# A change to a kernel

A Trainium2 kernel in raw Bass. Each change is traced through the code before it is run; then its result is given, and at the end why.

## The inputs

From the reference program:

~~~python
D_MODEL = 1024
BATCH = 1
SEQ = 256
DEPTH = 2
CTX_LEN = 256
GRID_W = 64
Q_BLOCK = 128
ROPE_THETA = 10000.0
EPS = 1e-6
MLA_HEADS = 6
MLA_Q_RANK = 256
MLA_KV_RANK = 128
MLA_NOPE = 64
MLA_ROPE = 32
MLA_V = 64
MLA_WIDTH = MLA_HEADS * MLA_V
GQA_HEADS = 6
GQA_KV_HEADS = 2
GQA_HEAD_DIM = 64
GQA_WIDTH = GQA_HEADS * GQA_HEAD_DIM
CONV_CH = 256
CONV_K = 31
MIX_WIDTH = MLA_WIDTH + GQA_WIDTH + CONV_CH
L_MLA_KV = 0
L_MLA_KR = L_MLA_KV + MLA_KV_RANK
L_GQA_K = L_MLA_KR + MLA_ROPE
L_GQA_V = L_GQA_K + GQA_KV_HEADS * GQA_HEAD_DIM
KV_COLS = L_GQA_V + GQA_KV_HEADS * GQA_HEAD_DIM
OFF_MLA_Q = 0
OFF_KV = OFF_MLA_Q + MLA_Q_RANK
OFF_GQA_Q = OFF_KV + KV_COLS
OFF_CONV = OFF_GQA_Q + GQA_WIDTH
OFF_GATE = OFF_CONV + 2 * CONV_CH
IN_COLS = OFF_GATE + MIX_WIDTH
N_MIXERS = 3
DA_HEADS = 8
DA_HEAD_DIM = 64
DA_V_DIM = 2 * DA_HEAD_DIM
ROPE_F = DA_HEAD_DIM // 4
FN_GROUPS = 8
FN_GROUP_DIM = D_MODEL // FN_GROUPS
HY_ORDER = 2
HY_EMB = 33
HY_BANDS = (HY_EMB - 1) // 2
def setup_inputs(seed=0):
    out = dict(first_inputs(seed))
    for name, value in second_inputs(seed + 1).items():
        if name != "x":
            out[name + "_2"] = value
    return out
def setup_inputs(seed=0):
    import zlib
    import numpy as np
    out = dict(_drawn_inputs(seed))
    spreads = {}
    factors = {'ctx': 3.001,
     'norm_w': 5.288,
     'b_mod': 4.539,
     'mla_q_norm': 7.526,
     'mla_kv_norm': 8.0,
     'gqa_q_norm': 8.0,
     'gqa_k_norm': 8.0,
     'conv_dw_b': 8.0,
     'conv_ln_w': 8.0,
     'conv_ln_b': 8.0,
     'conv_pw_b': 8.0,
     'norm1_g_2': 8.0,
     'norm2_g_2': 3.69,
     'attn_lq1_2': 5.543,
     'attn_lk1_2': 8.0,
     'attn_subln_g_2': 8.0,
     'fnet_b_o_2': 7.095,
     'final_g_2': 2.839}
    for name, (base, spread) in spreads.items():
        noise = np.random.default_rng([zlib.crc32(name.encode()), seed]).standard_normal(out[name].shape)
        drawn = base * np.exp(spread * noise) if base else spread * noise
        out[name] = __import__('jax').numpy.asarray(drawn.astype(out[name].dtype))
    for name, factor in factors.items():
        out[name] = (out[name] * factor).astype(out[name].dtype)
    return out
~~~

## The kernel

This version passes the check below. Parts that the changes do not touch are left out, as marked.

~~~python
from contextlib import ExitStack
import math
import numpy as np
import concourse.bass as bass
from concourse import mybir
F32 = mybir.dt.float32
I32 = mybir.dt.int32
U32 = mybir.dt.uint32
ALU = mybir.AluOpType
ACT = mybir.ActivationFunctionType
AX_X = mybir.AxisListType.X
P = 128
D = 1024
KT = D // P
LAT = 256
TOK = 512
EPS = 1e-6
GRID_W = 64
THETA = 10000.0
MLA_HEADS, NOPE, ROPE, MLA_V, Q_RANK = 6, 64, 32, 64, 256
QK = NOPE + ROPE
GQA_D = 64
CONV_CH, CONV_K = 256, 31
# ... lines 24 to 27 left out
DA_HEADS = 8
# ... lines 29 to 36 left out
RING = 4
MOE_RING = 7
FF_CHUNKS = D_FF // 512
R_NORM, R_N1, R_N2, R_FB, R_FINAL, R_FINAL2, R_C, R_BMOD, R_ADA, R_ALL = 0, 2, 4, 6, 7, 8, 9, 13, 19, 31
# ... lines 41 to 47 stand in the diff
    t[:, T_ONES:T_ONES + P] = 1.0
    i = np.arange(P)
    t[:, T_BONES:T_BONES + P] = (i[:, None] // 64 == i[None, :] // 64)
    def rotation(n, half):
        r = np.zeros((n, n), np.float32)
        for m in range(n):
            if m % (2 * half) < half:
                r[m + half, m] = -1.0
# ... lines 56 to 72 left out
    t[:, T_DFT:T_DFT + P], t[:, T_DFT + P:T_DFT + 2 * P] = np.cos(a), np.sin(a)
# ... lines 74 to 76 left out
    for h in range(2):
        t[:, T_DFTC + h * LAT:T_DFTC + (h + 1) * LAT] = norm * np.cos(b[h * P:(h + 1) * P])
        t[:, T_DFTS + h * LAT:T_DFTS + (h + 1) * LAT] = -norm * np.sin(b[h * P:(h + 1) * P])
    t[:, T_IOTA:T_IOTA + 256] = np.arange(256)
    t[:, T_UPPER:T_UPPER + P] = (i[:, None] < i[None, :])
# ... lines 82 to 87 stand in the diff
        self.g = 0
    def next(self):
        b, n = self.g % 8, self.g // 8
        self.g += 1
        return b, n
    def skip(self, n):
        self.g += n
def weight_chunks(a):
    def cols(w, c0, c1):
# ... lines 97 to 121 left out
def build(nc, a, table, out, dumps=None):
    chunks = weight_chunks(a)
    index = {}
    for i, (name, _) in enumerate(chunks):
        index.setdefault(name, []).append(i)
    landed_at, total = [], [0] * RING
    for i, (_, parts) in enumerate(chunks):
# ... lines 129 to 131 left out
    with ExitStack() as ctx:
        def sb(name, shape, dt=F32):
            return ctx.enter_context(nc.sbuf_tensor(name, shape, dt))
        def sem(name):
            return ctx.enter_context(nc.semaphore(name))
        ring = sb("ring", [P, RING * SLOT])
        X = sb("X", [P, KT, TOK])
        H = sb("H", [P, KT, TOK])
        tab = sb("tab", [P, T_ALL])
        vec = sb("vec", [P, KT, 32])
        svec = sb("svec", [P, 32])
        taps = sb("taps", [P, 2, 2 * CONV_K])
# ... lines 144 to 150 stand in the diff
        lprod = sb("lprod", [64, 2])
# ... lines 152 to 158 stand in the diff
        rinv = sb("rinv", [P, 2, 2])
        S_SCRATCH = 21400
        scratch = sb("scratch", [P, S_SCRATCH])
        def view(off, *shape):
# ... lines 163 to 181 left out
        SQ = view(10752, 7, TOK)
# ... lines 183 to 185 left out
        PR = view(17016, 2, 2, TOK)
# ... lines 187 to 193 left out
        Q2 = view(0, DA_HEADS, TOK)
# ... lines 195 to 231 left out
        bank = [ctx.enter_context(nc.psum_tensor(f"bank{b}", [P, 512], F32)) for b in range(8)]
        ident = tab[:, T_ID:T_ID + P]
        ones = tab[:, T_ONES:T_ONES + P]
        bones = tab[:, T_BONES:T_BONES + P]
# ... lines 236 to 239 left out
        bank_ready = [sem(f"bank_ready{b}") for b in range(8)]
        bank_taken = [sem(f"bank_taken{b}") for b in range(8)]
        pass_ready = [sem(f"pass_ready{b}") for b in range(8)]
        pass_taken = [sem(f"pass_taken{b}") for b in range(8)]
        weights_landed = [sem(f"weights_landed{s}") for s in range(MOE_RING)]
        weights_used = [sem(f"weights_used{s}") for s in range(MOE_RING)]
        table_landed = sem("table_landed")
        vectors_landed = sem("vectors_landed")
        x_landed = sem("x_landed")
        ctx2_landed = sem("ctx2_landed")
        cleared = sem("cleared")
        pads_clear = sem("pads_clear")
        act_chain = sem("act_chain")
        dve_chain = sem("dve_chain")
# ... lines 254 to 270 stand in the diff
        expdiff_ready = sem("expdiff_ready")
        mask_ready = sem("mask_ready")
        sel_ready = sem("sel_ready")
        list_ready = sem("list_ready")
        pick_ready = sem("pick_ready")
        moe_added = sem("moe_added")
        final_scaled = sem("final_scaled")
        stored = sem("stored")
        block = ctx.enter_context(nc.Block())
        def queries(l):
            return TOK if l == 0 else LAT
# ... lines 282 to 301 left out
        def unit1(l, u):
            per = 4 if l == 0 else 2
            stream = u % per // 2
            return u // per, stream, u % 2, (TOK, LAT)[stream]
        def norm_params(i):
            return [(TOK, 0, 1, 0, R_NORM), (TOK, 1, 1, 0, R_NORM + 1), (LAT, None, None, None, R_FINAL),
                    (TOK, 2, 1, 0, R_N1), (LAT, 2, 4, 3, R_N2), (LAT, 3, 1, 0, R_N1 + 1),
# ... lines 309 to 314 stand in the diff
                order.append(("w1", i))
                order.append(("w3", i))
                if i:
                    order.append(("w2", i - 1))
# ... lines 319 to 354 left out
        def _(sp):
# ... lines 356 to 381 left out
        def _(pool):
            nc.gpsimd.memset(UP_FLAT, 0.0).then_inc(pads_clear, 1)
            for l in range(2):
                pool.wait_ge(rope_ready, 8 * l + 4)
                for h in range(MLA_HEADS):
                    last = nc.gpsimd.tensor_copy(KM[64:96, h, :], KR[64:96, :])
                last.then_inc(keys_ready, 1)
        @block.tensor
        def _(pe):
# ... lines 391 to 397 stand in the diff
                    m.then_inc(weights_used[release.pop(0)], 1)
                return m
            def start():
                b, n = t.next()
                if n:
                    pe.wait_ge(bank_taken[b], n)
                return b, n
            def group(parts, out_of):
                b, _ = start()
                for i, (w, x_) in enumerate(parts):
                    m = product(out_of(bank[b]), w, x_, i == 0, i == len(parts) - 1)
                m.then_inc(bank_ready[b], 1)
            def chunk(name, k=KT, width=512, off=0):
                i = taken_chunks[0]
                assert chunks[i][0] == name, (chunks[i][0], name)
                taken_chunks[0] += 1
                pe.wait_ge(weights_landed[i % RING], landed_at[i])
                s0 = (i % RING) * SLOT
                return i % RING, ring[:, s0:s0 + k * width].rearrange("p (k n) -> p k n", k=k)
            def transposes(parts):
                b, _ = start()
                for dst, src, n in parts(bank[b]):
                    m = nc.tensor.transpose(dst, src, ident[0:n, 0:n])
                m.then_inc(bank_ready[b], 1)
            def mod_first(m, c):
                s, w = chunk(f"mod{m}.{c}")
                b, _ = start()
# ... lines 425 to 428 left out
                last.then_inc(bank_ready[b], 1)
# ... lines 430 to 432 left out
            def mod_pair(what, mc):
# ... lines 434 to 438 left out
                else:
                    rb, rn = row_turn[mc]
                    b, _ = start()
                    pe.wait_ge(bank_taken[rb], rn + 1)
                    for j in range(4):
                        last = nc.tensor.matmul(bank[b][:, 2 * j:2 * j + 2], modrow[:, c % 2, P * j:P * j + P],
                                                tab[:, T_SEL:T_SEL + 2], start=True, stop=True)
# ... lines 446 to 456 stand in the diff
                pe.wait_ge(h_ready, counts["h"])
            def columns(w, c0, width, rhs, out_of=None):
                group([(w[:, k, c0:c0 + width], rhs(k)) for k in range(w.shape[1])],
                      out_of or (lambda bk: bk[0:width, 0:rhs(0).shape[-1]]))
            def layer1(l):
                nq = queries(l)
                def hq(k):
                    return H[:, k, 0:nq]
# ... lines 465 to 475 left out
                b, _ = start()
# ... lines 477 to 480 left out
                last.then_inc(bank_ready[b], 1)
                release.append(s)
                s, w = chunk("in.gq", width=C_CONV - C_GQ)
                for j in range(3):
                    columns(w, P * j, P, hq)
                release.append(s)
                s, w = chunk("in.conv")
                for c in range(2):
                    columns(w, CONV_CH + P * c, P, hq)
# ... lines 490 to 509 stand in the diff
                    group([(wuq[:, j, QK * h:QK * h + QK], CQ[:, j, 0:nq]) for j in range(2)],
                          lambda bk: bk[0:QK, 0:nq])
                    group([(wukv[:, P * h:P * h + NOPE], CKV)], lambda bk: bk[0:NOPE, :])
                vcols = wukv.rearrange("p (h d) -> p h d", h=MLA_HEADS)[:, :, NOPE:NOPE + MLA_V]
                for tt in range(4):
                    group([(CKV[:, P * tt:P * tt + P], vcols)],
                          lambda bk: bk[:, 0:MLA_HEADS * MLA_V].rearrange("p (h d) -> p h d", h=MLA_HEADS))
                v_turn = t.g - 1
                release.append(s)
                for hp in range(3):
                    g = up_turns[2 * hp + 1]
                    pe.wait_ge(bank_taken[g % 8], g // 8 + 1)
# ... lines 522 to 533 stand in the diff
                pe.wait_ge(bank_taken[g % 8], g // 8 + 1)
                pe.wait_ge(bank_taken[v_turn % 8], v_turn // 8 + 1)
                for what, u in attention_steps((24, 12)[l], FILL[l]):
                    if what.startswith("mod"):
                        mod_pair(what, u)
                        continue
                    if what == "scale":
# ... lines 541 to 543 left out
                    if what == "scores":
                        for i in range(2):
                            b, _ = start()
# ... lines 547 to 554 left out
                            m.then_inc(bank_ready[b], 1)
                    else:
# ... lines 557 to 563 left out
                        if qt == 1:
                            b, _ = start()
                            for rb, rn in turns:
                                pe.wait_ge(bank_taken[rb], rn + 1)
                            for k in range(nk):
                                kt = k0 // P + k
                                for i in range(2):
# ... lines 571 to 573 left out
                                    else:
                                        kv = (h - MLA_HEADS) // 3
                                        v = VG[:, kt, GQA_D * kv:GQA_D * kv + GQA_D]
                                    last = product(bank[b][64 * i:64 * i + 64, 0:LAT], v, PT[:, i, k, :],
                                                   k == 0, k == nk - 1)
                            last.then_inc(bank_ready[b], 1)
# ... lines 580 to 586 stand in the diff
                    group([(pw[:, j, P * c:P * c + P], CONV[:, j, 0:nq]) for j in range(2)], lambda bk: bk[:, 0:nq])
                g = t.g - 1
                release.append(s)
                pe_mix_wait = (g % 8, g // 8 + 1)
                for c in range(2):
                    s, w = chunk(f"out{c}")
# ... lines 593 to 637 left out
            for h in range(2 * DA_HEADS):
                src = Q2 if h < DA_HEADS else K2
                rb, rn = q_turns[h]
                pe.wait_ge(bank_taken[rb], rn + 1)
# ... lines 642 to 644 left out
            pe.wait_ge(rope_ready, 16 + 2 * DA_HEADS)
            for vb, vn in v_turns:
                pe.wait_ge(bank_taken[vb], vn + 1)
            for what, u in attention_steps(2 * DA_HEADS, FILL[2]):
                if what.startswith("mod"):
                    mod_pair(what, u)
                elif what == "scores":
                    h, qt = u // 2, u % 2
                    for i in range(2):
                        b, _ = start()
                        r = slice(64 * i, 64 * i + 64)
                        product(bank[b][:, :], Q2[r, h, P * qt:P * qt + P], K2[r, h, :], True, True)\
                            .then_inc(bank_ready[b], 1)
                elif what == "values":
                    h, qt = u // 2, u % 2
                    pe.wait_ge(prob_ready, 36 + u + 1)
                    rb, rn = t.g % 8, t.g // 8
                    transposes(lambda bk: [(bk[:, P * k:P * k + P], PR2[:, u % 2, 0, P * k:P * k + P], P)
                                           for k in range(4)])
                    if qt == 1:
                        b, _ = start()
                        pe.wait_ge(bank_taken[rb], rn + 1)
                        for k in range(4):
                            last = product(bank[b][:, 0:LAT], V2[:, k, P * h:P * h + P], PT2[:, k, :], k == 0, k == 3)
# ... lines 669 to 678 stand in the diff
                    columns(w, P * j, P, lambda k: H[:, k, 0:LAT])
                release.append(s)
            norm(4)
            h_tiles()
            for c in range(FF_CHUNKS):
                s1, w1 = chunk(f"w1.{c}")
                s3, w3 = chunk(f"w3.{c}")
                for j in range(4):
                    columns(w1, P * j, P, lambda k: H[:, k, 0:LAT])
# ... lines 688 to 699 left out
            for g in range(KT):
                f_turns.append((t.g % 8, t.g // 8))
                b, _ = start()
# ... lines 703 to 705 left out
                last.then_inc(bank_ready[b], 1)
# ... lines 707 to 732 left out
            b, _ = start()
            nc.tensor.matmul(bank[b][0:1, 0:OVER], tab[0:EXPERTS, T_PART:T_PART + 1], SELR[0:EXPERTS, :],
                             start=True, stop=True)
            nc.tensor.matmul(bank[b][0:1, 3:4], tab[0:EXPERTS, T_ONES:T_ONES + 1], OVR[0:EXPERTS, :],
                             start=True, stop=True).then_inc(bank_ready[b], 1)
            for i in range(4):
                tt, half = i // 2, i % 2
# ... lines 740 to 747 left out
            with pe.Fori(0, passes) as j:
                order = moe_order()
                at = {c: i for i, c in enumerate(order)}
# ... lines 751 to 756 left out
                for half in range(2):
                    pe.wait_ge(pass_taken[5 + half], j * 2 + 1)
# ... lines 759 to 763 left out
                    last.then_inc(pass_ready[5 + half], 1)
# ... lines 765 to 770 left out
                for i in range(FF_CHUNKS + 1):
# ... lines 772 to 791 left out
                    if i:
# ... lines 793 to 797 left out
                        for q in range(4):
                            for half in range(2):
# ... lines 800 to 802 left out
                                if i == FF_CHUNKS and q == 3:
                                    last.then_inc(pass_ready[3 + half], 1)
                        release.append(s)
                pe.wait_ge(pass_taken[3], j + 2)
                pe.wait_ge(pass_taken[4], j + 2)
                for n, (b, per, use) in enumerate(((5, 2, 2), (6, 2, 2), (7, 2, 2), (2, 8, 8))):
                    pe.wait_ge(pass_taken[b], j * per + use)
                    for kk in range(2):
                        f = P * (2 * n + kk)
                        last = product(bank[b][:, LAT * kk:LAT * kk + LAT], YS[:, f:f + P], PGT, True, True)
                        if release and kk == 0:
# ... lines 814 to 822 stand in the diff
        @block.scalar
# ... lines 824 to 831 stand in the diff
                act.wait_ge(act_chain, chained[0])
            act.dma_start(tab[:, :], table).then_inc(table_landed, 16)
            for dst, src in small_loads:
                act.dma_start(dst, src).then_inc(vectors_landed, 16)
            def take(func, dst, src, b, n, **kw):
                act.wait_ge(bank_ready[b], n + 1)
                nc.scalar.activation(dst, src, func, **kw).then_inc(bank_taken[b], 1)
            def copy_and_square(dst, dsq, src, b, n):
                act.wait_ge(bank_ready[b], n + 1)
                nc.scalar.activation(dst, src, ACT.Copy)
                nc.scalar.activation(dsq, src, ACT.Square).then_inc(bank_taken[b], 1)
            def mod_step(what, mc):
# ... lines 844 to 873 stand in the diff
                    last.then_inc(h_ready, 1)
            def x_tiles():
                return [t.next() for _ in range(KT)]
            def layer1(l):
                nq = queries(l)
                for dst, j, w in ((CQ[:, 0, 0:nq], 0, nq), (CQ[:, 1, 0:nq], 1, nq), (CKV, 2, TOK)):
                    b, n = t.next()
                    copy_and_square(dst, SQ[:, j, 0:w], bank[b][:, 0:w], b, n)
                b, n = t.next()
# ... lines 883 to 885 left out
                b, n = t.next()
                take(ACT.Copy, VG, bank[b][:, :].rearrange("p (t d) -> p t d", t=4), b, n)
                for j in range(3):
                    b, n = t.next()
                    copy_and_square(QG[:, j, 0:nq], SQ[:, 4 + j, 0:nq], bank[b][:, 0:nq], b, n)
                for c in range(2):
                    b, n = t.next()
                    if c:
# ... lines 894 to 902 stand in the diff
                    b, n = t.next()
                    take(ACT.Copy, QM[0:QK, h, 0:nq], bank[b][0:QK, 0:nq], b, n)
                    b, n = t.next()
                    take(ACT.Copy, KM[0:NOPE, h, :], bank[b][0:NOPE, :], b, n)
                t.skip(4 + 3 + 1 + 1 + 3)
                waiting = []
                def exps(u, turns):
                    _, _, _, keys = unit1(l, u)
                    act.wait_ge(max_ready, 24 * l + u + 1)
                    for i, (b, n) in enumerate(turns):
                        nc.scalar.activation(PR[:, u % 2, i, 0:keys], bank[b][:, 0:keys], ACT.Exp,
                                             scale=QK ** -0.5 if unit1(l, u)[0] < 3 else GQA_D ** -0.5,
                                             bias=nbias[:, u % 2, i:i + 1], accum_out=rsum[:, u % 2, i:i + 1])\
                            .then_inc(bank_taken[b], 1)
                for what, u in attention_steps((24, 12)[l], FILL[l]):
# ... lines 918 to 923 left out
                    if what == "scores":
                        waiting.append((u, [t.next(), t.next()]))
                        if u < 2:
                            exps(*waiting.pop())
                    else:
# ... lines 929 to 931 left out
                        take(ACT.Copy, PT[:, 1, 0:nk, P * qt:P * qt + P],
                             bank[b][:, 0:keys].rearrange("p (k q) -> p k q", k=nk), b, n)
                        if qt == 1:
                            t.skip(1)
                        if waiting:
                            exps(*waiting.pop())
                b, n = t.next()
                act.wait_ge(bank_taken[b], n + 1)
# ... lines 940 to 947 stand in the diff
                last.then_inc(conv_act, 1)
                t.skip(2)
                return x_tiles()
            vector_turn = t.next()
            t.skip(1)
# ... lines 953 to 966 left out
            act.wait_ge(bank_ready[x[0][0]], x[0][1] + 1)
# ... lines 968 to 985 left out
            def exps2(u, turns):
                act.wait_ge(max_ready, 36 + u + 1)
                for i, (b, n) in enumerate(turns):
                    nc.scalar.activation(PR2[:, u % 2, i, :], bank[b][:, :], ACT.Exp, scale=GQA_D ** -0.5,
                                         bias=nbias[:, u % 2, i:i + 1], accum_out=rsum[:, u % 2, i:i + 1])\
                        .then_inc(bank_taken[b], 1)
            for what, u in attention_steps(2 * DA_HEADS, FILL[2]):
                if what.startswith("mod"):
                    mod_step(what, u)
                elif what == "scores":
                    waiting.append((u, [t.next(), t.next()]))
                    if u < 2:
                        exps2(*waiting.pop())
                elif what == "values":
                    h, qt = u // 2, u % 2
                    b, n = t.next()
                    take(ACT.Copy, PT2[:, :, P * qt:P * qt + P],
                         bank[b][:, :].rearrange("p (k q) -> p k q", k=4), b, n)
                    if qt == 1:
                        ob, on = t.next()
                    if waiting:
# ... lines 1007 to 1014 stand in the diff
                b, n = t.next()
                if i >= 2:
                    act.wait_ge(bank_taken[used[i - 2][0]], used[i - 2][1] + 1)
                take(ACT.Silu, SI2[:, i % 2, :], bank[b][:, 0:LAT], b, n)
                used.append(t.next())
            norm(5, x_tiles())
            for g in range(KT):
                b, n = t.next()
# ... lines 1023 to 1031 left out
            nc.scalar.activation(EXD, DIF, ACT.Exp).then_inc(expdiff_ready, 1)
# ... lines 1033 to 1066 left out
        def _(dve):
# ... lines 1068 to 1070 left out
            counts = {"roots": 0, "rope": 0}
            mod_last = {}
            def link(ins):
                chained[0] += 1
                ins.then_inc(dve_chain, 1)
                dve.wait_ge(dve_chain, chained[0])
            def ready():
                b, n = t.next()
                dve.wait_ge(bank_ready[b], n + 1)
                return b, n
            def written(b, n):
                dve.wait_ge(bank_taken[b], n + 1)
            def bcast(x_, shape, axis):
                return x_.unsqueeze(axis).broadcast_to(shape)
            def mod_step(what, mc):
                if what == "mod first":
                    t.skip(1)
                    return
                m, c = mc
                b, n = ready()
                part, k0 = c // 2, 4 * (c % 2)
                r = R_BMOD + 3 * m + part if m < 2 else R_ADA + 6 * (m - 2) + part
# ... lines 1093 to 1103 stand in the diff
                    written(*mod_last[m])
                    for s, _, _ in streams(n_tok):
# ... lines 1106 to 1112 stand in the diff
                    for s, t0, t1 in streams(n_tok):
                        col = vec[:, k, r:r + 1] if m is None else scale_col[:, k, s:s + 1]
# ... lines 1115 to 1126 stand in the diff
                    b, n = ready()
                    if x_written:
                        written(*x_written[k])
                    for s, t0, t1 in streams(n_tok):
                        last = v.scalar_tensor_tensor(X[:, k, t0:t1], bank[b][:, t0:t1],
                                                      mod[m][:, KT * part + k, s:s + 1], X[:, k, t0:t1],
                                                      ALU.mult, ALU.add)
# ... lines 1134 to 1136 left out
            def rotate(x_, rotated, c_, s_, tmp_, b):
                if counts["rope"]:
                    dve.wait_ge(rope_ready, counts["rope"])
                counts["rope"] += 1
                v.tensor_tensor(tmp_, rotated, s_, ALU.mult).then_inc(bank_taken[b], 1)
                link(v.tensor_tensor(x_, x_, c_, ALU.mult))
                return v.tensor_tensor(x_, x_, tmp_, ALU.add)
            def row_max(u, turns, keys, scale):
                for i, (b, n) in enumerate(turns):
                    dve.wait_ge(bank_ready[b], n + 1)
                    last = v.tensor_reduce(nmax[:, u % 2, i:i + 1], bank[b][:, 0:keys], AX_X, ALU.max, negate=True)
                link(last)
                v.tensor_scalar(nbias[:, u % 2, :], nmax[:, u % 2, :], scale, None, ALU.mult).then_inc(max_ready, 1)
            def layer1(l, x_written):
                nq = queries(l)
                ns = nq // LAT
                t.skip(9)
                for c in range(2):
                    gb, gn = t.next()
                    b, n = ready()
                    dve.wait_ge(bank_taken[gb], gn + 1)
                    if c == 0:
                        dve.wait_ge(pads_clear, 1)
                    v.tensor_tensor(UP[:, c, 0:ns, PAD:PAD + LAT],
                                    bank[b][:, 0:nq].rearrange("p (s t) -> p s t", s=ns),
# ... lines 1162 to 1180 stand in the diff
                r32 = [32, 2, LAT]
                for hp in range(3):
                    b, n = ready()
                    rotate(QM[64:96, 2 * hp:2 * hp + 2, 0:LAT], bank[b][64:96, :].rearrange("p (h q) -> p h q", h=2),
                           bcast(cos32, r32, 1), bcast(sin32, r32, 1),
                           ROTS[64:96, :].rearrange("p (h q) -> p h q", h=2), b).then_inc(rope_ready, 1)
                b, n = ready()
# ... lines 1188 to 1211 left out
                conv = tap_steps()
# ... lines 1213 to 1215 left out
                for what, u in attention_steps(units, FILL[l]):
# ... lines 1217 to 1236 left out
                    else:
# ... lines 1238 to 1242 left out
                        if qt == 1:
                            b, n = ready()
                            t0 = LAT * stream
                            v.tensor_tensor(H[:, pair, t0:t0 + LAT], bank[b][:, 0:LAT], GATE[:, pair, t0:t0 + LAT],
                                            ALU.mult).then_inc(bank_taken[b], 1)
                b, n = ready()
                dve.wait_ge(conv_ready, l + 1)
                for c in range(2):
                    last = v.scalar_tensor_tensor(CONV[:, c, 0:nq], bank[b][:, 0:nq], -1.0 / CONV_CH, CONV[:, c, 0:nq],
# ... lines 1252 to 1270 stand in the diff
            b, n = ready()
            v.tensor_copy(vec[:, :, 0:R_ALL], bank[b][:, 0:256].rearrange("p (k r) -> p k r", k=KT)[:, :, 0:R_ALL])\
                .then_inc(bank_taken[b], 1)
            b, n = ready()
            v.tensor_copy(svec[:, 0:S_ALL], bank[b][:, 0:S_ALL])
            v.tensor_copy(taps[:, :, :], bank[b][:, 32:32 + 124].rearrange("p (c k) -> p c k", c=2))\
                .then_inc(bank_taken[b], 1)
            written(b, n)
# ... lines 1279 to 1294 left out
            for k in range(KT):
                b, n = ready()
                v.tensor_copy(X[:, k, LAT:TOK], bank[b][:, 0:LAT]).then_inc(bank_taken[b], 1)
# ... lines 1298 to 1315 left out
            for what, u in attention_steps(2 * DA_HEADS, FILL[2]):
# ... lines 1317 to 1321 left out
                elif what == "scale":
# ... lines 1323 to 1325 left out
                    link(v.reciprocal(rinv[:, s, :], rsum[:, s, :]))
                    link(v.tensor_tensor(rinv[:, s, 1:2], rinv[:, s, 1:2], nlam[:, :], ALU.mult))
                    link(v.tensor_scalar(PR2[:, s, 1, :], PR2[:, s, 1, :], rinv[:, s, 1:2], None, ALU.mult))
                    v.scalar_tensor_tensor(PR2[:, s, 0, :], PR2[:, s, 0, :], rinv[:, s, 0:1], PR2[:, s, 1, :],
# ... lines 1330 to 1339 stand in the diff
                sb_, sn = t.next()
                b, n = ready()
                dve.wait_ge(bank_taken[sb_], sn + 1)
                v.tensor_tensor(HID[:, i, :], SI2[:, i % 2, :], bank[b][:, 0:LAT], ALU.mult).then_inc(bank_taken[b], 1)
# ... lines 1344 to 1358 left out
            for g in range(KT):
                if g % 2:
                    b, n = ready()
                    v.tensor_copy(H[:, g, 0:LAT], bank[b][:, 0:LAT]).then_inc(bank_taken[b], 1)
# ... lines 1363 to 1381 left out
            v.tensor_tensor(MASK, OH1, OH2, ALU.add).then_inc(mask_ready, 1)
# ... lines 1383 to 1405 left out
            v.tensor_scalar(SELR[0:EXPERTS, :], iota[0:EXPERTS, 0:OVER], RNK[0:EXPERTS, :], OVR[0:EXPERTS, :],
                            ALU.is_equal, ALU.mult).then_inc(sel_ready, 1)
# ... lines 1408 to 1419 left out
            with dve.Fori(0, passes) as j:
# ... lines 1421 to 1432 left out
                for i in range(FF_CHUNKS):
# ... lines 1434 to 1437 left out
                    v.tensor_tensor(HI, SIL, bank[1][:, :], ALU.mult).then_inc(pass_taken[1], 1)
# ... lines 1439 to 1480 left out
~~~

## The check

Each version is built for the chip and then run in the instruction-level simulator with its race detector on. The run must end, and the outputs must be finite and agree with the reference within bounds. A version can fail by a data race, a semaphore race, a deadlock, NaN or inf, wrong values, a read of memory that it has not written, or a refusal by the build. The simulator fills memory that was never written with NaN and refuses most reads of bytes that still belong to an earlier tile.

## Change 1, to the kernel above

~~~diff
--- before.py
+++ after.py
@@ -41,7 +41,7 @@
 S_MQ, S_MKV, S_GQ, S_GK, S_DWB, S_LNW, S_LNB, S_PWB, S_SUB, S_ALL = 0, 4, 6, 8, 10, 14, 18, 22, 26, 27
 T_ID, T_ONES, T_BONES, T_ROT, T_ROT32 = 0, 128, 256, 384, 512
 T_COS, T_SIN, T_COS32, T_SIN32 = 544, 800, 1056, 1312
-T_DFT, T_DFTC, T_DFTS, T_IOTA, T_UPPER, T_SEL, T_PART, T_ALL = 1568, 1824, 2336, 2848, 3104, 3232, 3234, 3236
+T_DFT, T_DFTC, T_DFTS, T_IOTA, T_UPPER, T_SEL, T_PART, T_RED, T_ALL = 1568, 1824, 2336, 2848, 3104, 3232, 3234, 3235, 3240
 def constant_table():
     t = np.zeros((P, T_ALL), np.float32)
     t[:, T_ID:T_ID + P] = np.eye(P)
@@ -82,6 +82,8 @@
     t[:, T_SEL] = i % 32 == 0
     t[:, T_SEL + 1] = i % 32 == 1
     t[:, T_PART] = i
+    t[:, T_RED], t[:, T_RED + 1], t[:, T_RED + 2] = 1 / D, 1 / Q_RANK, 1 / P
+    t[:64, T_RED + 3] = t[64:, T_RED + 4] = 1 / GQA_D
     return t
 class Turns:
     def __init__(self):
@@ -144,7 +146,7 @@
         mod = [sb(f"mod{m}", [P, (24, 24, 48, 48)[m], 2]) for m in range(4)]
         cond = sb("cond", [P, 2, KT, 32])
         modrow = sb("modrow", [P, 2, 512])
-        rstd = sb("rstd", [P, 2, TOK])
+        root = sb("root", [P, 4, 48])
         scale_col = sb("scale_col", [P, KT, 2])
         router = sb("router", [P, KT, EXPERTS])
         lqk = sb("lqk", [64, 4])
@@ -152,7 +154,6 @@
         lexp = sb("lexp", [P, 2])
         nlam = sb("nlam", [P, 1])
         subg = sb("subg", [P, 1])
-        eps_col = sb("eps_col", [P, 1])
         nmax = sb("nmax", [P, 2, 2])
         nbias = sb("nbias", [P, 2, 2])
         rsum = sb("rsum", [P, 2, 2])
@@ -254,17 +255,16 @@
         pool_chain = sem("pool_chain")
         cond_ready = sem("cond_ready")
         squares_ready = sem("squares_ready")
-        rstd_ready = sem("rstd_ready")
+        seed_ready = sem("seed_ready")
+        root_ready = sem("root_ready")
         scaled_ready = sem("scaled_ready")
         h_ready = sem("h_ready")
-        normed = sem("normed")
         rope_ready = sem("rope_ready")
         keys_ready = sem("keys_ready")
         max_ready = sem("max_ready")
         prob_ready = sem("prob_ready")
         conv_ready = sem("conv_ready")
         conv_sq = sem("conv_sq")
-        convn_ready = sem("convn_ready")
         conv_act = sem("conv_act")
         lam_in = sem("lam_in")
         diff_ready = sem("diff_ready")
@@ -309,6 +309,19 @@
                     (LAT, 3, 4, 3, R_N2 + 1), (LAT, None, None, None, R_FINAL2)][i]
         def squares(i):
             return view(10752 if i < 5 else 12288, KT, TOK)
+        def layer_specs(l):
+            nq = queries(l)
+            return [([SQ[:, 0, 0:nq], SQ[:, 1, 0:nq]], 1, 1, nq), ([SQ[:, 2, :]], 2, 1, TOK),
+                    ([SQ[:, 3, :]], 3, 2, TOK)] + [([SQ[:, 4 + j, 0:nq]], 3, 2, nq) for j in range(3)]
+        def conv_specs(l):
+            return [([PR[:, 0, c, 0:queries(l)] for c in range(2)], 1, 1, queries(l))]
+        DA_SPECS = [([Q2[:, h, 0:LAT]], 2, 1, LAT) for h in range(DA_HEADS)]
+        def spec_columns(specs):
+            at, c = [], 0
+            for _, _, nb, n in specs:
+                at.append(c)
+                c += nb * (n // P)
+            return at, c
         def moe_order():
             order = []
             for i in range(FF_CHUNKS):
@@ -391,7 +404,7 @@
             t = Turns()
             taken_chunks = [0]
             release = []
-            counts = {"h": 0, "squares": 0, "normed": 0, "conv": 0}
+            counts = {"h": 0, "squares": 0, "roots": 0}
             def product(out_, w, x_, first, last):
                 m = nc.tensor.matmul(out_, w, x_, start=first, stop=last)
                 if release and not last:
@@ -446,11 +459,32 @@
                     last.then_inc(bank_ready[b], 1)
             def norm(i):
                 n_tok, m = norm_params(i)[:2]
-                b, _ = start()
+                banks = [start()[0] for _ in range(n_tok // P)]
                 for k in range(KT):
                     counts["squares"] += 1
                     pe.wait_ge(squares_ready, counts["squares"])
-                    last = product(bank[b][:, 0:n_tok], ones, squares(i)[:, k, 0:n_tok], k == 0, k == KT - 1)
+                    for tt, b in enumerate(banks):
+                        last = product(bank[b][:, 0:1], squares(i)[:, k, P * tt:P * tt + P],
+                                       tab[:, T_RED:T_RED + 1], k == 0, k == KT - 1)
+                        if k == KT - 1:
+                            last.then_inc(bank_ready[b], 1)
+                spread_roots([(None, 0, 1, n_tok)])
+            def spread_roots(specs):
+                counts["roots"] += 1
+                pe.wait_ge(root_ready, counts["roots"])
+                for c0, (_, _, nb, n) in zip(spec_columns(specs)[0], specs):
+                    b, _ = start()
+                    for tt in range(n // P):
+                        r = root[:, 3, c0 + nb * tt:c0 + nb * tt + nb].unsqueeze(2).broadcast_to([P, nb, P // nb])
+                        last = nc.tensor.matmul(bank[b][:, P * tt:P * tt + P], r, ident, start=True, stop=True)
+                    last.then_inc(bank_ready[b], 1)
+            def sums_of_squares(specs):
+                b, _ = start()
+                for c0, (tiles, red, nb, n) in zip(spec_columns(specs)[0], specs):
+                    for tt in range(n // P):
+                        for k, sq in enumerate(tiles):
+                            last = product(bank[b][:, c0 + nb * tt:c0 + nb * tt + nb], sq[:, P * tt:P * tt + P],
+                                           tab[:, T_RED + red:T_RED + red + nb], k == 0, k == len(tiles) - 1)
                 last.then_inc(bank_ready[b], 1)
             def h_tiles():
                 counts["h"] += KT
@@ -490,20 +524,23 @@
                     columns(w, P * c, P, hq)
                 release.append(s)
                 sq_wait(l, 9)
-                group([(ones, SQ[:, j, 0:nq]) for j in range(2)], lambda bk: bk[:, 0:nq])
-                group([(ones, SQ[:, 2, :])], lambda bk: bk[:, :])
-                group([(bones, SQ[:, 3, :])], lambda bk: bk[:, :])
-                for j in range(3):
-                    group([(bones, SQ[:, 4 + j, 0:nq])], lambda bk: bk[:, 0:nq])
-                for c in range(2):
-                    s, w = chunk(f"in.g{c}")
-                    for j in range(4):
-                        columns(w, P * j, P, hq)
-                    release.append(s)
+                sums_of_squares(layer_specs(l))
+                s, w = chunk("in.g0")
+                for j in range(4):
+                    columns(w, P * j, P, hq)
+                release.append(s)
+                g_scale = t.g
+                spread_roots(layer_specs(l))
+                scaled = [((g_scale + i) % 8, (g_scale + i) // 8 + 1) for i in range(6)]
+                s, w = chunk("in.g1")
+                for j in range(4):
+                    columns(w, P * j, P, hq)
+                release.append(s)
                 s, w = chunk("small", k=1, width=SLOT)
                 wuq = w[:, 0, 0:2 * UQ_COLS].rearrange("p (k n) -> p k n", k=2)
                 wukv = w[:, 0, 2 * UQ_COLS:2 * UQ_COLS + UKV_COLS]
-                pe.wait_ge(normed, counts["normed"] + 2)
+                for i in range(2):
+                    pe.wait_ge(bank_taken[scaled[i][0]], scaled[i][1])
                 up_turns = []
                 for h in range(MLA_HEADS):
                     up_turns.append(t.g)
@@ -522,12 +559,11 @@
                     group([(rot32, QM[64:96, 2 * hp:2 * hp + 2, 0:LAT])],
                           lambda bk: bk[64:96, :].rearrange("p (h q) -> p h q", h=2))
                 group([(rot32, KR[64:96, 0:LAT])], lambda bk: bk[64:96, 0:LAT])
-                pe.wait_ge(normed, counts["normed"] + 3)
+                for i in range(2, 6):
+                    pe.wait_ge(bank_taken[scaled[i][0]], scaled[i][1])
                 group([(rot, KG[:, 0, 0:LAT])], lambda bk: bk[:, 0:LAT])
                 for j in range(3):
-                    pe.wait_ge(normed, counts["normed"] + 4 + j)
                     group([(rot, QG[:, j, 0:LAT])], lambda bk: bk[:, 0:LAT])
-                counts["normed"] += 6
                 pe.wait_ge(rope_ready, 8 * (l + 1))
                 pe.wait_ge(keys_ready, l + 1)
                 g = up_turns[-1] + 1
@@ -580,7 +616,8 @@
                 pe.wait_ge(conv_ready, l + 1)
                 group([(ones, CONV[:, c, 0:nq]) for c in range(2)], lambda bk: bk[:, 0:nq])
                 pe.wait_ge(conv_sq, l + 1)
-                group([(ones, PR[:, 0, c, 0:nq]) for c in range(2)], lambda bk: bk[:, 0:nq])
+                sums_of_squares(conv_specs(l))
+                spread_roots(conv_specs(l))
                 pe.wait_ge(conv_act, l + 1)
                 s, pw = chunk("pw", k=2, width=CONV_CH)
                 for c in range(2):
@@ -669,10 +706,10 @@
                         last.then_inc(bank_ready[b], 1)
                         o_turn = (b, (t.g - 1) // 8)
             pe.wait_ge(bank_taken[o_turn[0]], o_turn[1] + 1)
-            for h in range(DA_HEADS):
-                group([(ones, Q2[:, h, 0:LAT])], lambda bk: bk[:, 0:LAT])
-            counts["normed"] += DA_HEADS
-            pe.wait_ge(normed, counts["normed"])
+            sums_of_squares(DA_SPECS)
+            spread_roots(DA_SPECS)
+            for g in range(t.g - DA_HEADS, t.g):
+                pe.wait_ge(bank_taken[g % 8], g // 8 + 1)
             for c in range(2):
                 s, w = chunk(f"wo{c}")
                 for j in range(4):
@@ -814,9 +851,13 @@
                             last.then_inc(weights_used[release.pop(0)], 1)
                     last.then_inc(pass_ready[b], 1)
             norm(7)
+            scaled_turn = t.g - 1
             for i in range(4):
                 tt, half = i // 2, i % 2
-                pe.wait_ge(final_scaled, 4 * half + 4)
+                if half == 0:
+                    pe.wait_ge(final_scaled, 4)
+                else:
+                    pe.wait_ge(bank_taken[scaled_turn % 8], scaled_turn // 8 + 1)
                 transposes(lambda bk: [(bk[:, P * k:P * k + P], H[:, 4 * half + k, P * tt:P * tt + P], P)
                                        for k in range(4)])
             turn_log["pe"] = t.g
@@ -824,8 +865,7 @@
         def _(act):
             t = Turns()
             chained = [0]
-            counts = {"scaled": 0, "roots": 0, "normed": 0}
-            root_users = []
+            counts = {"scaled": 0}
             def link(ins):
                 chained[0] += 1
                 ins.then_inc(act_chain, 1)
@@ -844,30 +884,29 @@
                 b, n = t.next()
                 if what == "mod first":
                     take(ACT.Copy, modrow[:, mc[1] % 2, :], bank[b][:, :], b, n)
-            def root(scale, n_tok, head=False):
-                i = len(root_users)
-                if i >= 2 and root_users[i - 2]:
-                    act.wait_ge(normed, root_users[i - 2])
-                if head:
-                    counts["normed"] += 1
-                root_users.append(counts["normed"] if head else None)
-                b, n = t.next()
-                r = rstd[:, i % 2, 0:n_tok]
-                take(ACT.Ln, r, bank[b][:, 0:n_tok], b, n, scale=scale, bias=eps_col[:, 0:1])
+            def seed(columns):
+                b, n = (t.g - 1) % 8, (t.g - 1) // 8
                 act.wait_ge(bank_taken[b], n + 1)
-                nc.scalar.activation(r, r, ACT.Exp, scale=-0.5).then_inc(rstd_ready, 1)
+                link(nc.scalar.activation(root[:, 1, 0:columns], root[:, 0, 0:columns], ACT.Ln))
+                nc.scalar.activation(root[:, 1, 0:columns], root[:, 1, 0:columns], ACT.Exp, scale=-0.5)\
+                    .then_inc(seed_ready, 1)
             def norm(i, written):
                 n_tok, m, _, shift, _ = norm_params(i)
                 for k in range(KT):
                     if written:
                         act.wait_ge(bank_taken[written[k][0]], written[k][1] + 1)
                     nc.scalar.activation(squares(i)[:, k, 0:n_tok], X[:, k, 0:n_tok], ACT.Square).then_inc(squares_ready, 1)
-                root(1.0 / D, n_tok)
+                t.skip(n_tok // P)
+                seed(n_tok // P)
+                rb, rn = t.next()
                 if m is None:
                     return
                 for k in range(KT):
-                    counts["scaled"] += 1
-                    act.wait_ge(scaled_ready, counts["scaled"])
+                    if k < KT - 1:
+                        counts["scaled"] += 1
+                        act.wait_ge(scaled_ready, counts["scaled"])
+                    else:
+                        act.wait_ge(bank_taken[rb], rn + 1)
                     for s, t0, t1 in streams(n_tok):
                         last = nc.scalar.activation(H[:, k, t0:t1], H[:, k, t0:t1], ACT.Identity,
                                                     bias=mod[m][:, shift * KT + k, s:s + 1])
@@ -894,9 +933,11 @@
                         act.wait_ge(bank_taken[vb], vn + 1)
                     take(ACT.Sigmoid, SIG[:, 0:nq], bank[b][:, 0:nq], b, n)
                     vb, vn = t.next()
-                for scale, w in [(1 / Q_RANK, nq), (1 / P, TOK), (1 / GQA_D, TOK)] + [(1 / GQA_D, nq)] * 3:
-                    root(scale, w, head=True)
+                t.skip(1)
+                seed(spec_columns(layer_specs(l))[1])
                 for j in range(KT):
+                    if j == 4:
+                        t.skip(6)
                     b, n = t.next()
                     take(ACT.Silu, GATE[:, j, 0:nq], bank[b][:, 0:nq], b, n)
                 for h in range(MLA_HEADS):
@@ -940,8 +981,10 @@
                 for c in range(2):
                     last = nc.scalar.activation(PR[:, 0, c, 0:nq], CONV[:, c, 0:nq], ACT.Square)
                 last.then_inc(conv_sq, 1)
-                root(1 / CONV_CH, nq)
-                act.wait_ge(convn_ready, l + 1)
+                t.skip(1)
+                seed(spec_columns(conv_specs(l))[1])
+                t.skip(1)
+                act.wait_ge(bank_taken[(t.g - 1) % 8], (t.g - 1) // 8 + 1)
                 for c in range(2):
                     last = nc.scalar.activation(CONV[:, c, 0:nq], CONV[:, c, 0:nq], ACT.Silu,
                                                 bias=svec[:, S_LNB + 2 * l + c:S_LNB + 2 * l + c + 1])
@@ -1007,8 +1050,9 @@
                         exps2(*waiting.pop())
                     if qt == 1:
                         copy_and_square(H[:, h, 0:LAT], Q2[:, h, 0:LAT], bank[ob][:, 0:LAT], ob, on)
-            for h in range(DA_HEADS):
-                root(1 / P, LAT, head=True)
+            t.skip(1)
+            seed(spec_columns(DA_SPECS)[1])
+            t.skip(DA_HEADS)
             norm(4, x_tiles())
             used = []
             for i in range(FF_TILES):
@@ -1093,11 +1137,20 @@
                 v.tensor_tensor(mod[m][:, 4 * c:4 * c + 4, :], bank[b][:, 0:8].rearrange("p (k s) -> p k s", k=4),
                                 bcast(vec[:, k0:k0 + 4, r], [P, 4, 2], 2), ALU.add).then_inc(bank_taken[b], 1)
                 mod_last[m] = (b, n)
-            def root():
-                t.skip(1)
+            def squares_in(columns, per_bank):
+                for c in range(0, columns, per_bank):
+                    b, n = ready()
+                    v.tensor_scalar(root[:, 0, c:c + per_bank], bank[b][:, 0:per_bank], EPS, None, ALU.add)\
+                        .then_inc(bank_taken[b], 1)
+                written(b, n)
+            def newton(columns):
+                m, y, p_, r = (root[:, i, 0:columns] for i in range(4))
                 counts["roots"] += 1
-                dve.wait_ge(rstd_ready, counts["roots"])
-                return rstd[:, (counts["roots"] - 1) % 2, :]
+                dve.wait_ge(seed_ready, counts["roots"])
+                link(v.tensor_tensor(p_, y, y, ALU.mult))
+                link(v.tensor_tensor(p_, p_, m, ALU.mult))
+                link(v.tensor_scalar(p_, p_, -0.5, 1.5, ALU.mult, ALU.add))
+                v.tensor_tensor(r, y, p_, ALU.mult).then_inc(root_ready, 1)
             def norm(i, x_written):
                 n_tok, m, scale, _, r = norm_params(i)
                 if m is not None:
@@ -1106,7 +1159,10 @@
                         last = v.scalar_tensor_tensor(scale_col[:, :, s], mod[m][:, KT * scale:KT * scale + KT, s], 1.0,
                                                       vec[:, :, r], ALU.add, ALU.mult)
                     link(last)
-                rs = root()
+                squares_in(n_tok // P, 1)
+                newton(n_tok // P)
+                rb, _ = ready()
+                rs = bank[rb]
                 for k in range(KT):
                     if x_written:
                         written(*x_written[k])
@@ -1115,12 +1171,12 @@
                         dst = X if i == 2 else H
                         last = v.scalar_tensor_tensor(dst[:, k, t0:t1], X[:, k, t0:t1], col, rs[:, t0:t1],
                                                       ALU.mult, ALU.mult)
-                    if m is not None:
+                    if k == KT - 1:
+                        last.then_inc(bank_taken[rb], 1)
+                    elif m is not None:
                         last.then_inc(scaled_ready, 1)
                     elif i == 7:
                         last.then_inc(final_scaled, 1)
-                if i == 2:
-                    link(last)
             def residual(m, part, n_tok, x_written):
                 turns = []
                 for k in range(KT):
@@ -1162,19 +1218,22 @@
                                     SIG[:, 0:nq].rearrange("p (s t) -> p s t", s=ns), ALU.mult)\
                         .then_inc(bank_taken[b], 1)
                 glu = (b, n)
-                rs = root()
+                columns = spec_columns(layer_specs(l))[1]
+                squares_in(columns, columns)
+                newton(columns)
+                t.skip(4)
+                b, n = ready()
                 for j in range(2):
                     last = v.scalar_tensor_tensor(CQ[:, j, 0:nq], CQ[:, j, 0:nq],
-                                                  svec[:, S_MQ + 2 * l + j:S_MQ + 2 * l + j + 1], rs[:, 0:nq],
+                                                  svec[:, S_MQ + 2 * l + j:S_MQ + 2 * l + j + 1], bank[b][:, 0:nq],
                                                   ALU.mult, ALU.mult)
-                last.then_inc(normed, 1)
+                last.then_inc(bank_taken[b], 1)
                 for x_, r, w in [(CKV, S_MKV, TOK), (KG[:, 0, :], S_GK, TOK)] \
                         + [(QG[:, j, 0:nq], S_GQ, nq) for j in range(3)]:
-                    rs = root()
-                    v.scalar_tensor_tensor(x_, x_, svec[:, r + l:r + l + 1], rs[:, 0:w],
-                                           ALU.mult, ALU.mult).then_inc(normed, 1)
-                t.skip(8)
-                t.skip(2 * MLA_HEADS)
+                    b, n = ready()
+                    v.scalar_tensor_tensor(x_, x_, svec[:, r + l:r + l + 1], bank[b][:, 0:w],
+                                           ALU.mult, ALU.mult).then_inc(bank_taken[b], 1)
+                t.skip(4 + 2 * MLA_HEADS)
                 for tt in range(4):
                     b, n = ready()
                     v.tensor_copy(VM[:, tt, :], bank[b][:, 0:MLA_HEADS * MLA_V]).then_inc(bank_taken[b], 1)
@@ -1252,19 +1311,21 @@
                                                   ALU.mult, ALU.add)
                 last.then_inc(bank_taken[b], 1)
                 written(b, n)
-                rs = root()
+                columns = spec_columns(conv_specs(l))[1]
+                squares_in(columns, columns)
+                newton(columns)
+                rb, _ = ready()
                 for c in range(2):
                     last = v.scalar_tensor_tensor(CONV[:, c, 0:nq], CONV[:, c, 0:nq],
-                                                  svec[:, S_LNW + 2 * l + c:S_LNW + 2 * l + c + 1], rs[:, 0:nq],
-                                                  ALU.mult, ALU.mult)
-                last.then_inc(convn_ready, 1)
+                                                  svec[:, S_LNW + 2 * l + c:S_LNW + 2 * l + c + 1],
+                                                  bank[rb][:, 0:nq], ALU.mult, ALU.mult)
+                last.then_inc(bank_taken[rb], 1)
                 for c in range(2):
                     b, n = ready()
                     v.scalar_tensor_tensor(H[:, 6 + c, 0:nq], bank[b][:, 0:nq],
                                            svec[:, S_PWB + 2 * l + c:S_PWB + 2 * l + c + 1], GATE[:, 6 + c, 0:nq],
                                            ALU.add, ALU.mult).then_inc(bank_taken[b], 1)
                 return residual(l, 2, nq, x_written)
-            v.memset(eps_col[:, :], EPS)
             v.memset(cond[:, :, :, :], 0.0).then_inc(cleared, 1)
             dve.wait_ge(vectors_landed, VECTORS_IN)
             v.tensor_tensor(lprod[:, :], lqk[:, 0:4:2], lqk[:, 1:4:2], ALU.mult).then_inc(lam_in, 1)
@@ -1330,10 +1391,13 @@
                                            ALU.mult, ALU.add).then_inc(prob_ready, 1)
                 else:
                     t.skip(1 + u % 2)
+            columns = spec_columns(DA_SPECS)[1]
+            squares_in(columns, columns)
+            newton(columns)
             for h in range(DA_HEADS):
-                rs = root()
-                v.scalar_tensor_tensor(H[:, h, 0:LAT], H[:, h, 0:LAT], subg[:, 0:1], rs[:, 0:LAT],
-                                       ALU.mult, ALU.mult).then_inc(normed, 1)
+                b, n = ready()
+                v.scalar_tensor_tensor(H[:, h, 0:LAT], H[:, h, 0:LAT], subg[:, 0:1], bank[b][:, 0:LAT],
+                                       ALU.mult, ALU.mult).then_inc(bank_taken[b], 1)
             x = residual(2, 2, LAT, x)
             norm(4, x)
             for i in range(FF_TILES):
~~~

### Trace

1. Hunks in order.
- Table: `T_RED` = 3235, `T_ALL` = 3240, five columns of reciprocals.
- Buffers: `rstd` and `eps_col` go; `root` [128, 4, 48] comes.
- Semaphores: `rstd_ready`, `normed`, `convn_ready` go; `seed_ready`, `root_ready` come.
- Spec helpers: `layer_specs`, `conv_specs`, `DA_SPECS`, `spec_columns`.
- PE: `norm` takes one bank per 128 tokens plus one spread bank; the layer, conv and DA sums share one bank, then spread; waits on `normed` become waits on `bank_taken`.
- PE end: the second half waits for the spread bank.
- ACT: `seed` replaces `root`; skips change; the last scaled tile is awaited through `bank_taken`.
- DVE: `squares_in` and `newton`; PSUM `bank[rb]` replaces `rs`; `link(last)` for i == 2 and the eps memset go.

2. Do the table columns and widths fit? `T_RED`..`T_RED+4` are 3235..3239, inside 3240, and 3235 follows `T_PART` 3234. Layer 0 needs 4 + 4 + 8 + 3*8 = 40 columns, layer 1 needs 2 + 4 + 8 + 3*4 = 26, conv 4 or 2, DA 8*2 = 16. All are at most 48. Space shrinks: 768 bytes replace 4096, and the table grows by 16.

3. Is the arithmetic right? `product(bank[:, c0..], sq[:, P*tt:...], tab[RED])` gives lhsT.T @ rhs: output partition = token, value = channel sum times the reciprocal. CQ uses red 1 over two tiles (1/256), CKV uses 1/128, KG and QG use the two columns that hold 1/64 on each half. Conv uses red 1, and `CONV_CH` is also 256. DA uses 1/128. The spread has lhsT[k, m] = root[k, c0 + nb*tt + m // (P/nb)] and rhs = `ident`, so out[m, n] is the root of token n, on the right half for nb = 2. The stationary operand has 128 columns in both cases (1*128 or 2*64), read with step 0 in its last dimension, partitions from dim 0. The Trainium skill's SBUF page bars partition steps outside dim 0. On the builder's own checks of such a stationary operand the printed code shows nothing.

4. Newton: m = mean + EPS, y = exp(-0.5 ln m), p = y*y*m, then 1.5 - 0.5p, r = y*p. That is one correct refinement of m^-0.5. Each step that reads the former's result is behind `link`, and m is behind `written(b, n)`. The reader of y waits on `seed_ready`, which the ACT Exp increments after the linked Ln.

5. Could two accumulation groups share a bank while open? The PSUM page of the Trainium skill warns that a second `first_mm` clears the first group's bits. In `norm`, k is outer and tt inner, but each tt has its own bank, so nothing is cleared. In `sums_of_squares`, k is innermost: columns c0..c0+nb are finished before the next start. Starting clears bits, not finished data. Spread matmuls are single start/stop writes to separate columns.

6. Turn counts. `norm`: PE n_tok/128 + 1; ACT `t.skip(n_tok // P)` then `t.next()`; DVE `squares_in` with per_bank 1, then `ready()`. For 512 tokens all give 5; for 256 all give 3. Layer: let sums be S. PE has g0 at S+1..S+4, spread S+5..S+10, g1 S+11..S+14. ACT skips 1, takes four, skips 6 at j == 4, takes four. DVE reads S, skips 4, reads six, skips 4 + 12. Conv: mean, sums, spread, two pw on all three. DA: 1 + 8 on all three; ACT skips 1 and 8.

7. Deadlock in the layer? Spread turn S+8 reuses S's bank, taken by `squares_in`. S+9 and S+10 reuse the banks of g0 tiles 0 and 1, taken by ACT Silu after `seed`. `seed` needs only S taken, and DVE's Newton needs only the seed. PE waits `root_ready` after g0, which neither depends on. g1's first turn S+11 reuses g0 tile 2; S+13 needs spread S+5 taken, which DVE does freely. In DA, turn G+8 reuses G, taken before the roots are ready. No cycle.

8. Ring release: `product` releases only when not last. The first layer sum has two tiles, so k = 0 releases in.conv's slot. g0's slot waits through the raw spread matmuls and goes at g1's first product; in.g1's landing needs no release of it within four slots. `then_inc(bank_ready)` falls on last products or raw matmuls, so no instruction gets both increments.

9. Reuse of `root`. Row 0: the next `squares_in` follows a Newton that waited for the seed's reading. Row 1: the next Ln waits for a DVE bank release that comes after the previous final multiply in DVE order, and the Trainium skill calls that queue strict FIFO. Row 3: DVE waits `bank_ready` for every spread bank before another Newton (1, 6, 1, 8), so PE has read all of it. `roots` counts advance once per specification on both sides.

10. Removed `normed` waits. wuq and wukv products read CQ and CKV after spread banks 0 and 1 are taken; their increments ride on the last CQ write and the CKV write. Rotations of KG and QG wait for banks 2..5. DVE's rotation then waits for PE's product, so its in-place read of KG is ordered after its own scaling. DVE's first read of ACT-written CQ, QG or H lies behind `seed_ready`, a later ACT increment. wo reads H after all eight DA banks.

11. `scaled_ready`: seven increments per norm with m, seven ACT waits; the eighth tile uses `bank_taken[rb]`, raised by the last DVE write. norm(7) makes seven `final_scaled` increments; half 0 asks 4, half 1 asks the bank of `t.g - 1`, the spread. Conv's Silu waits for turn `t.g - 1` after the skip, also its spread.

12. Does dropping `link(last)` for i == 2 expose X? The lines between this norm and norm(3) are left out in part. DVE's later read of X in norm(3) lies behind its `link` on `scale_col`, and behind `squares_in` and `newton`, each waiting on work later than the write. ACT's squares could be exposed only if hidden ACT waits rested on an increment ahead of norm(2). The printed copies into `X[:, k, LAT:TOK]` raise `bank_taken`; whether norm(2) precedes them is not printed. This stays an open risk.

13. PSUM operands: each new `scalar_tensor_tensor` takes one tensor from PSUM and a pointer scalar from SBUF, so the rule of at most one PSUM tensor input holds. A bank in use by DVE gets no PE write until `bank_taken`. After the `Fori` loop, norm(7) takes three turns; PE's products there wait for squares of X, whose ACT waits on `moe_added` are hidden.

14. Weighing: no printed line gives a fault. The riskiest new access is PE's read of `root[:, 3]` against the next Newton, closed by `b, n = ready()` over every spread bank; the riskiest removal is the link at i == 2, partly hidden. The forecast is that the version passes.

Verdict before the run: it passes the check (chance of passing: 80 in 100).

### Result

The version was refused by the build.

~~~text
AssertionError: matmul: the stationary operand (lhsT) lowers to [[192, 128], [1, 1], [0, 128]], which must be a [K, M] pattern with exactly one free dimension (got 3 dims including the partition dim); slice or rearrange lhsT so its free dims merge (the compiler back end: "RHS AP can only have one free dimension")
  line 402, in build: @block.tensor
  line 654, in _: norm(l)
  line 471, in norm: spread_roots([(None, 0, 1, n_tok)])
  line 479, in spread_roots: last = nc.tensor.matmul(bank[b][:, P * tt:P * tt + P], r, ident, start=True, stop=True)
~~~

## Trying a fix

The build refuses the stationary operand of the spread matmul at line 479: its pattern may have one free dimension, and [[192, 128], [1, 1], [0, 128]] has two. 192 is the row of `root`, 4 * 48; [1, 1] is the kept slice of nb = 1 columns; [0, 128] comes from `.unsqueeze(2).broadcast_to([P, nb, P // nb])`. The change added that line. The call from `norm` met it first; layer specifications with nb = 2 would give [1, 2], [0, 64], which no merging makes a single step. A repair has to supply a stationary operand with one free dimension per matmul. Broadcasting a one-column slice supplies it, with one matmul per column into its own P // nb output partitions. Mending `spread_roots` covers every caller; the printed `sums_of_squares` and `norm` products already use contiguous one-dimensional stationary slices.

~~~diff
--- before.py
+++ after.py
@@ -476,6 +476,9 @@
                     b, _ = start()
                     for tt in range(n // P):
-                        r = root[:, 3, c0 + nb * tt:c0 + nb * tt + nb].unsqueeze(2).broadcast_to([P, nb, P // nb])
-                        last = nc.tensor.matmul(bank[b][:, P * tt:P * tt + P], r, ident, start=True, stop=True)
+                        for i in range(nb):
+                            w, c = P // nb, c0 + nb * tt + i
+                            last = nc.tensor.matmul(bank[b][w * i:w * i + w, P * tt:P * tt + P],
+                                                    root[:, 3, c:c + 1].broadcast_to([P, w]), ident,
+                                                    start=True, stop=True)
                     last.then_inc(bank_ready[b], 1)
             def sums_of_squares(specs):
~~~

Each stationary operand should lower to [[192, 128], [0, 128]] or [[192, 128], [0, 64]], one free dimension. Outputs start at partition 0 or 64, as the values products already do, and the halves share no quadrant. `bank_ready` still rises once, on the last matmul, and no turn count changes. The risks are that the builder objects to step 0 or to broadcasting a sliced column, and that the hidden ordering around X at i == 2 now shows. Chance of passing: 77 in 100.

The patched version passed the check.

The run confirms that the builder accepts a one-column slice of `root` broadcast with step 0, and that the check then passes; it was not run on a chip. The patch cures the fault and keeps the change and its order. It adds one matmul per token tile where nb is 2: 16 more in the spread of layer 0 and 10 more in that of layer 1. No other printed place needs mending.

## Why change 1 failed

The deciding rule is the builder's limit on the shape of a stationary operand, and it comes from the message: what counts is the number of free dimensions, not the number of columns. Here the dimension of size 1, [1, 1], was not folded away beside [0, 128], so it counted too.

Before the change the sums of squares took `ones` and `bones` as stationary operands. Both are plain slices of `tab` with one free dimension, so they kept within the limit.

On a chip. The build refuses this version, so no program exists and nothing reaches a chip.

The trace in hindsight. Step 3 went wrong. It wrote the operand out, "128 columns in both cases (1*128 or 2*64)", and tested it only against the partition rule. It then left open whether the builder accepts such an operand and did not carry that doubt further; step 14 said "no printed line gives a fault". That 128 columns in total suffice was assumed, without asking how many free dimensions carry them.

The printed code shows the dimensions, though not the builder's rule: `unsqueeze(2)` adds one for either value of nb. Step 13 checked the PSUM operands of the new vector instructions but not the matmul's stationary side.

The risk left open in step 12, the removed `link(last)`, is also in the patched version, which changes only `spread_roots`; the simulator raised nothing there. The column counts of step 2 (40, 26, 4 or 2, 16) and the turn counts of step 6 hold. The last sentence of step 9 is worded falsely: `counts["roots"]` advances once per call of `spread_roots` and of `newton`, so once for the six specifications of a layer and not once per specification; the two sides still match.

To carry over. When a change feeds a matmul without `perf_mode=DoubleRow` a new view as its stationary operand, broadcast or not, write out its step and count pairs and check that exactly one free dimension remains after merging; a size-1 dimension left beside the one that `unsqueeze` adds counted against it here, and steps 1 and 0 with counts above 1 cannot merge.
